# A change to a kernel

A Trainium2 kernel in Tile. Each change is traced through the code before it is run; then its result is given, and at the end why.

## The inputs

From the reference program:

~~~python
D_MODEL = 1024
BATCH = 1
SEQ = 512
DEPTH = 2
CHUNK = 64
N_A_LAYERS = DEPTH // 2
N_B_LAYERS = DEPTH - N_A_LAYERS
A_HEADS = 8
A_KEY_DIM = 128
A_VAL_DIM = D_MODEL // A_HEADS
A_FORGET_DIM = A_HEADS * A_KEY_DIM
A_IN_DIM = 2 * A_FORGET_DIM + 2 * D_MODEL
B_HEADS = 16
B_HEAD_DIM = D_MODEL // B_HEADS
B_DIM = B_HEADS * B_HEAD_DIM
B_PAST_CHUNKS = 8
B_BAND = (B_PAST_CHUNKS + 1) * CHUNK
REL_CLIP = 256
N_REL = REL_CLIP + CHUNK
FFN_DIM = -(-8 * D_MODEL // (3 * 256)) * 256
NORM_EPS = 1e-6
N_MOD = 6
MASK_VALUE = -1e30
MIN_FORGET = 1e-30
DEPTH_2 = 1
D_INNER = D_MODEL
M_WIDTH = D_INNER // 2
M_HEADS = 4
M_HEAD_DIM = M_WIDTH // M_HEADS
H_WIDTH = D_INNER - M_WIDTH
H_GROUPS = 8
HYENA_ORDER = 2
N_DIR = 2
CHUNK_2 = 128
FILTER_EMB = 33
FILTER_HIDDEN = 64
N_SIN = 3
DECAY_TARGET = 1e-2
FAST_DECAY_PCT = 0.3
SLOW_DECAY_PCT = 1.5
D_FF = 4 * D_MODEL
N_GATE = 2 * N_DIR * M_HEADS
EPS = 1e-6
OFF_MQ = 0
OFF_MK = OFF_MQ + M_WIDTH
OFF_HV = OFF_MK + M_WIDTH
def setup_inputs(seed=0):
    out = dict(first_inputs(seed))
    for name, value in second_inputs(seed + 1).items():
        if name != "x":
            out[name + "_2"] = value
    return out
def setup_inputs(seed=0):
    import zlib
    import numpy as np
    out = dict(_drawn_inputs(seed))
    spreads = {}
    factors = {'norm_mix': 6.774,
     'norm_ffn': 4.657,
     'a_out_norm': 7.838,
     'kv_norm': 8.0,
     'b_rel_bias': 2.927}
    for name, (base, spread) in spreads.items():
        noise = np.random.default_rng([zlib.crc32(name.encode()), seed]).standard_normal(out[name].shape)
        drawn = base * np.exp(spread * noise) if base else spread * noise
        out[name] = __import__('jax').numpy.asarray(drawn.astype(out[name].dtype))
    for name, factor in factors.items():
        out[name] = (out[name] * factor).astype(out[name].dtype)
    return out
~~~

## The kernel

This version passes the check below. Parts that the changes do not touch are left out, as marked.

~~~python
from contextlib import ExitStack, contextmanager
import numpy as np
import concourse.bass as bass
import concourse.tile as tile
from concourse import mybir
F32 = mybir.dt.float32
F32R = mybir.dt.float32r
U8 = mybir.dt.uint8
AF = mybir.ActivationFunctionType
ALU = mybir.AluOpType
PSUM = bass.MemoryType.PSUM
# ... lines 12 to 22 stand in the diff
ALL = slice(0, T)
HALF = (slice(0, 256), slice(256, 512))
TS8 = [slice(i * 128, i * 128 + 128) for i in range(8)]
TS = TS8[:4]
# ... lines 27 to 79 left out
def prep(inp):
# ... lines 81 to 83 left out
    mod = np.concatenate([a["mod_w"][0], a["kv_mod_w"], a["mod_w"][1]], axis=1)
# ... lines 85 to 114 left out
    qq, mm = np.arange(128)[:, None], np.arange(512)[None, :]
# ... lines 116 to 122 left out
    for blk, src in enumerate((0, 8, 4, 12)):
# ... lines 124 to 172 left out
        self.w, self.r, self.by = {}, {}, {}
        self.table = 0
        self.held = []
# ... lines 176 to 183 left out
        ps = dims[0][0] or 1
        lo = hi = ap.offset % ps
        for st, n in dims[1:]:
# ... lines 187 to 201 left out
        name, ps, lo, hi = g
# ... lines 203 to 249 left out
        for name, ps, lo, hi in op.ins + op.outs:
            w, by = self._arr(self.w, name, ps)[lo:hi], self._arr(self.by, name, ps)[lo:hi]
            s = max(s, (w - self.SAME[op.eng] * (by == code)).max())
        for name, ps, lo, hi in op.outs:
# ... lines 254 to 257 left out
        name, ps, lo, hi = self.region(ap)
# ... lines 259 to 261 left out
        for name, ps, lo, hi in op.ins:
            a = self._arr(self.r, name, ps)[lo:hi]
            np.maximum(a, end + op.hold, out=a)
        for name, ps, lo, hi in op.outs:
# ... lines 266 to 398 left out
    def tile(self, shape, dt, name=None, tag=None, bufs=1):
        if tag is None:
            return self.pool.tile(shape, dt, name=name)
        old = self.given.setdefault(tag, [])
        if len(old) >= bufs:
            self.plan.flush(old[-bufs])
        t = self.pool.tile(shape, dt, tag=tag, bufs=bufs, name=name)
        if len(old) >= bufs:
            self.plan.follow(old[-bufs], t)
        old.append(t.tensor.name)
        return t
# ... lines 410 to 426 left out
class Kern:
    def __init__(self, ctx, tc, I, out, stop=None):
        self.ctx, self.tc, self.I, self.out, self.stop = ctx, tc, I, out, stop
# ... lines 430 to 435 left out
        self.wp = pool("w")
        self.ps = pool("ps", space=PSUM)
# ... lines 438 to 441 left out
        self.uh = t([128, 8, T], F32R, name="uh")
        self.ul = t([128, 8, T], F32R, name="ul")
# ... lines 444 to 448 left out
        self.ident = t([128, 128], F32, name="ident")
# ... lines 450 to 460 left out
    def pool(self, name, **k):
        with self.tc.tile_pool(name=name, bufs=1, **k) as p:
# ... lines 463 to 469 left out
        for k in range(0, 8, 4):
            self.nc.sync.dma_start(out=self.h[:, k:k + 4, :], in_=xT[:, k:k + 4, :])
# ... lines 472 to 478 stand in the diff
            yield lambda: len(self.banks_free) >= n
        last = {i: float(self.plan.last_use(x)) if x else 0.0 for i, x in self.banks_free.items()}
        take = sorted(last, key=last.get)[:n]
        for i in take:
            del self.banks_free[i]
        yield last[take[-1]]
        out = []
        for i in take:
            b = self.ps.tile([128, T], F32, tag=f"b{i}", bufs=1, name=f"b{i}")
            self.bank_of[b.tensor.name] = i
            out.append(b)
        return out
    def free(self, *bs):
        for b in bs:
            self.banks_free[self.bank_of.pop(b.tensor.name)] = b.tensor.name
    def st(self):
        return self.ps.tile([128, T], F32, tag="st", bufs=1, name="st")
    def spawn(self, gen, prio=1, oprio=0):
        j = Job(gen, prio, oprio)
        self.jobs.append(j)
        return j
# ... lines 500 to 536 left out
        if not all(j.done for j in jobs):
# ... lines 538 to 554 left out
    def place(self, dt):
        i = min(self.places, key=lambda i: self.plan.last_use(self.places[i]) if self.places[i] else 0.0)
        del self.places[i]
        return self.wp.tile([128, 1024], dt, tag=f"w{i}", bufs=1, name="w"), i
    def give(self, t, i):
        self.places[i] = t.tensor.name
    def load(self):
        while self.n_dma < len(self.ent) and len(self.places) > 2 + self.reserve and len(self.raws) < RAW:
            kind, src, key = self.ent[self.n_dma]
# ... lines 564 to 569 left out
        for n, (kind, src, key) in enumerate(self.ent):
# ... lines 571 to 594 left out
        for _ in range(n):
# ... lines 596 to 609 left out
    def split(self, src, hi, lo):
        nc = self.nc
        nc.scalar.activation(out=hi, in_=src, func=AF.Copy)
        nc.vector.tensor_tensor(out=lo, in0=src, in1=hi.bitcast(F32), op=ALU.subtract)
    def mod_block(self, key, raw):
        nc = self.nc
        s, kc, jp = key
# ... lines 617 to 648 left out
    def mod(self, i):
        return self.mods[:, i * 8:i * 8 + 8]
    def mm3(self, ps, wh, wl, xh, xl, first, last):
        mm = self.nc.tensor.matmul
        mm(ps, lhsT=wh, rhs=xh, start=first, stop=False)
        mm(ps, lhsT=wh, rhs=xl, start=False, stop=False)
        mm(ps, lhsT=wl, rhs=xh, start=False, stop=last)
    def unit_mm(self, ps, u, off, kcs, xh, xl, sl, flag=None):
        hi, lo = u
        for i, kc in enumerate(kcs):
# ... lines 659 to 665 left out
        ps, = yield from self.banks(1)
# ... lines 667 to 729 left out
    def sq_add(self, src, acc, first, scale=1.0, eng=None):
# ... lines 731 to 740 left out
    def col(self, n=4):
        return self.tmp.tile([128, 8], F32, tag="col", bufs=8, name="col")[:, :n]
    def col_sums(self, acc, sl, sel=None):
        ps = self.st()
        sel = self.ones[:, 0:1] if sel is None else sel
        tiles, g = range(sl.start // 128, sl.stop // 128), sel.shape[1]
        for j, i in enumerate(tiles):
            self.nc.tensor.matmul(ps[:, j * g:j * g + g], lhsT=acc[:, TS[i]], rhs=sel, start=True, stop=True)
        return ps[:, :len(tiles) * g]
    def col_rsqrt(self, x, out, scale=1.0 / 1024):
        self.nc.scalar.activation(out=out, in_=x, func=AF.Sqrt, scale=scale, bias=self.eps)
        self.nc.vector.reciprocal(out, out)
    def spread(self, ps, col, groups=1):
        for j in range(col.shape[1] // groups):
# ... lines 755 to 761 stand in the diff
        self.col_rsqrt(self.col_sums(sq, ALL, sel), c, scale)
        yield [c]
        ps, = yield from self.banks(1)
        self.spread(ps, c, g)
        return ps
    def make_u(self, r, sl, s, b, uh, ul, pace=None):
        nc = self.nc
        n = sl.stop - sl.start
        prev = None
        for kc in range(9):
            if pace:
                yield "pace"
            t = None
            if kc < 8:
                t = self.t512()[:, :n]
                nc.vector.scalar_tensor_tensor(out=t, in0=self.h[:, kc, sl], scalar=s[:, kc:kc + 1],
                                               in1=r, op0=ALU.mult, op1=ALU.mult)
                nc.scalar.activation(out=uh[:, kc, sl], in_=t, func=AF.Identity, bias=b[:, kc:kc + 1])
            if prev is not None:
                nc.vector.scalar_tensor_tensor(out=ul[:, kc - 1, sl], in0=prev, scalar=b[:, kc - 1:kc],
                                               in1=uh[:, kc - 1, sl].bitcast(F32), op0=ALU.add, op1=ALU.subtract)
            prev = t
# ... lines 784 to 788 left out
        sl = HALF[half]
# ... lines 790 to 794 left out
        ps, = yield from self.banks(1)
# ... lines 796 to 815 left out
    def ffn(self, l, chains, g, after_norm, extra=None):
        nc = self.nc
        nxt = {}
# ... lines 819 to 824 left out
        for p, (c0, c1) in enumerate(FFN_PARTS):
            m0 = c0
            if p == 0:
                pss = yield from self.first_group([("fi", l, m) for m in (0, 22, 1, 23)], chains, self.uh, self.ul)
# ... lines 829 to 831 left out
            for m in range(m0, c1):
                pg = yield from self.full_unit(("fi", l, m), self.uh, self.ul)
                pu = yield from self.full_unit(("fi", l, m + 22), self.uh, self.ul)
                act(m - c0, pg, pu)
            keys = [("fo", l, p, mo) for mo in range(8)]
            if p < len(FFN_PARTS) - 1:
                yield from self.out_gemm(keys, range(c1 - c0), self.bh, self.bl, self.resid(g(), None))
                continue
            stats = self.t512("nacc", 1)
            def after(half):
# ... lines 842 to 847 stand in the diff
            mk8 = hp.tile([128, 8, 128], U8, name="mk8")
            for i in range(2):
                t = self.t512()
# ... lines 851 to 856 stand in the diff
                if h % 4 < 2:
                    return self.h[:, 4 * (h % 4) + "qfkg".index(n), :]
                return hp.tile([128, T], F32, tag=f"{n}{h % 4}", bufs=1, name=n)
            def ev_q(h, ps):
# ... lines 861 to 863 left out
                ev["q", h] = q
            def ev_z(h, ps):
# ... lines 866 to 868 left out
                nc.scalar.activation(out=k, in_=ps, func=AF.Sigmoid, scale=-1.0)
# ... lines 870 to 880 left out
            def do_v(pair):
                pss = yield from self.tok_pair("av", pair)
                if pair > 1:
                    yield from self.wait(*heads[:2 * pair - 2])
                if pair % 2:
                    vh = hp.tile([128, 4, 256], F32R, tag="vh", bufs=1, name="vh")
                    vl = hp.tile([128, 4, 256], F32R, tag="vl", bufs=1, name="vl")
                else:
                    vh, vl = (x[:, 6:8, :].rearrange("p a (b c) -> p (a b) c", b=2) for x in (self.bh, self.bl))
                for tt in range(4):
                    self.split(pss[tt][:, :256], vh[:, tt, :], vl[:, tt, :])
                self.free(*pss)
                ev["v", 2 * pair] = ev["v", 2 * pair + 1] = (vh, vl)
            pss = yield from self.first_group([("aq", 0), ("az", 0), ("ag", 0)], chains, self.uh, self.ul)
            ev_q(0, pss[0])
# ... lines 896 to 902 stand in the diff
                    if h > 3:
                        yield from self.wait(heads[h - 4])
# ... lines 905 to 911 stand in the diff
            yield from self.out_gemm([("aoA", m) for m in range(8)], range(5), self.bh, self.bl,
                                     self.resid(g1, None), flag="ao")
            yield from self.wait(*heads)
        return (yield from self.tail("aoB", g1, then_next))
    def tail(self, key, g1, then_next):
        stats = self.t512("nacc", 1)
        nxt = {}
        def after(half):
            nxt[half] = self.spawn(self.norm_half(stats, half, then_next), -1, -1)
        yield from self.proj_tail(key, (5, 6, 7), self.resid(g1, stats), after)
        return nxt
    def tok_pair(self, key, pair):
        mm = self.nc.tensor.matmul
        pss = None
        for half in range(2):
# ... lines 927 to 929 left out
            for i in range(4):
# ... lines 931 to 933 left out
                for tt in range(4):
                    ts, o = TS[tt], pss[tt][:, :256]
                    mm(o, lhsT=self.uh[:, kc, ts], rhs=hi[:, ws], start=kc == 0, stop=False)
                    mm(o, lhsT=self.uh[:, kc, ts], rhs=lo[:, ws], start=False, stop=False)
                    mm(o, lhsT=self.ul[:, kc, ts], rhs=hi[:, ws], start=False, stop=kc == 7)
            self.done(u)
        return pss
    def lower_bound(self, hp):
        nc = self.nc
        a = self.V("a_lb")
        sm = hp.tile([128, 8], F32, name="sm")
        lb = hp.tile([128, 8], F32, name="lb")
        oml = hp.tile([128, 8], F32, name="oml")
        nc.vector.tensor_tensor(out=sm, in0=a, in1=a, op=ALU.subtract)
        nc.scalar.activation(out=sm, in_=sm, func=AF.Exp)
        nc.vector.reciprocal(lb, sm)
        nc.vector.tensor_tensor(out=sm, in0=sm, in1=lb, op=ALU.mult)
# ... lines 951 to 957 stand in the diff
        vc = TS[h % 2]
        mm, tt = nc.tensor.matmul, nc.vector.tensor_tensor
        if h > 1:
            yield from self.wait(heads[h - 2])
        at = hp.tile([128, 4, 128], F32, tag="at", bufs=2, name="at")
        yield [q, k]
        ps, = yield from self.banks(1)
        for i in range(4):
            mm(ps[:, TS[i]], lhsT=k[:, TS[i]], rhs=q[:, TS[i]], start=True, stop=True)
        qf = q
        tt(out=qf, in0=q, in1=f, op=ALU.mult)
        tt(out=at, in0=ps.rearrange("p (i t) -> p i t", i=4), in1=self.ident.unsqueeze(1).to_broadcast([128, 4, 128]),
# ... lines 970 to 998 left out
        x = self.t512()[:, :384].rearrange("p (i t) -> p i t", i=3)
        tsc = nc.vector.tensor_scalar
        tsc(out=x[:, 0, :], in0=qf[:, TS[3]], scalar1=dt[:, 2:3], scalar2=None, op0=ALU.mult)
        tsc(out=x[:, 1, :], in0=qf[:, TS[2]], scalar1=dt[:, 1:2], scalar2=None, op0=ALU.mult)
        tsc(out=x[:, 2, :], in0=x[:, 0, :], scalar1=dt[:, 1:2], scalar2=None, op0=ALU.mult)
        yield [x]
        pa, pb = yield from self.banks(2)
        for ps, c, i, b in ((pa, 0, 0, qf[:, TS[1]]), (pa, 1, 0, x[:, 1, :]), (pa, 2, 0, x[:, 2, :]),
                            (pa, 3, 2, qf[:, TS[3]]), (pb, 0, 1, qf[:, TS[2]]), (pb, 1, 1, x[:, 0, :])):
            mm(ps[:, TS[c]], lhsT=k[:, TS[i]], rhs=b, start=True, stop=True)
        if not self.rows_free:
# ... lines 1010 to 1028 stand in the diff
        for i in range(4):
            c0 = min(i * 128, 256)
            self.mm3(po[:, c0:], vh[:, i, vc], vl[:, i, vc], rows[i][0], rows[i][1], i == 0, i == 3)
        self.rows_free = True
        sq = self.t512("hs", 2)
        nc.scalar.activation(out=sq, in_=po, func=AF.Square)
        yield [sq]
        pr = yield from self.token_rms(sq, 1.0 / 128)
        r = self.t512("hs", 2)
        nc.scalar.activation(out=r, in_=pr, func=AF.Copy)
        self.free(pr)
        tt(out=r, in0=po, in1=r, op=ALU.mult)
        self.free(po)
        nc.vector.scalar_tensor_tensor(out=r, in0=r, scalar=self.V("a_out_norm", 0), in1=g, op0=ALU.mult, op1=ALU.mult)
        if h > 5:
            yield from self.wait(heads[h - 1])
        self.split(r, self.bh[:, h, :], self.bl[:, h, :])
        self.flags.add(("ao", h))
    def tok_major(self, key, nhalf, xh, xl, evict):
        mm = self.nc.tensor.matmul
# ... lines 1049 to 1064 left out
    def attention(self, ukv, chains, mix1, g1, then_next):
# ... lines 1066 to 1070 left out
        def kev(p, ps):
            for e, t in enumerate((self.bh, self.bl)):
                a, c = slice(64 * e, 64 * e + 64), slice(64 - 64 * e, 128 - 64 * e)
                self.split(ps[a, :], t[a, p, :], t[c, p, :])
# ... lines 1075 to 1078 left out
        mj = self.spawn(mix1(), 0)
# ... lines 1080 to 1082 left out
        yield from self.tok_major("kv", 2, ukh, ukl, lambda c, tt, ps: nc.scalar.activation(
            out=v[:, tt, c * 512:c * 512 + 512], in_=ps, func=AF.Copy))
        yield from self.wait(mj)
# ... lines 1086 to 1091 stand in the diff
                    b = self.t512("hs", 2)
                    nc.gpsimd.dma_start(out=b, in_=self.I["rbias"][h])
                    bias[h] = b
            load_bias(0)
            load_bias(1)
            heads = []
            for p in range(8):
                ps = yield from self.full_unit(("bq", p), self.uh, self.ul)
                if p:
                    yield from self.flag("scored", 2 * p - 1)
                for e in range(2):
                    sl = slice(64 * e, 64 * e + 64)
                    for r in (sl, slice(64 - 64 * e, 128 - 64 * e)):
                        nc.scalar.activation(out=qz[e][0][r, :], in_=ps[sl, :], func=AF.Copy, scale=0.125)
                    nc.vector.scalar_tensor_tensor(out=qz[e][1][sl, :], in0=ps[sl, :], scalar=0.125,
                                                   in1=qz[e][0][sl, :].bitcast(F32), op0=ALU.mult, op1=ALU.subtract)
                self.free(ps)
# ... lines 1109 to 1122 stand in the diff
        if h >= 2:
            yield from self.flag("transposed", h - 2)
        k, rows_e = (self.bh, self.bl)[e][:, p, :], slice(64 * e, 64 * e + 64)
        b = bias.pop(h)
        pr = [ap.tile([128, (j + 1) * 128], F32, tag=f"p{j}", bufs=2, name="pr") for j in range(4)]
        st = ap.tile([128, 16], F32, tag="st", bufs=3, name="st")
        mx, sm = st[:, 0:4], st[:, 4:8]
        for j in (3, 2, 1, 0):
            w = (j + 1) * 128
            n = max(w, 256)
            yield [qz[0], qz[1], k, b]
            ps, = yield from self.banks(1)
            mm(ps[:, :n], lhsT=qz[0][:, TS[j]], rhs=k[:, :n], start=True, stop=False)
            mm(ps[:, :n], lhsT=qz[1][rows_e, TS[j]], rhs=k[rows_e, :n], start=False, stop=True)
            nc.vector.tensor_tensor_reduce(out=pr[j], in0=ps[:, :w], in1=b[:, 512 - w:], scale=1.0, scalar=-3e38,
# ... lines 1138 to 1140 left out
        load_bias(h + 2)
        nc.vector.tensor_scalar(out=st[:, 8:12], in0=mx, scalar1=-1.0, scalar2=None, op0=ALU.mult)
        for j in (3, 2, 1, 0):
# ... lines 1144 to 1172 stand in the diff
        po, = yield from self.banks(1)
        for i in range(4):
            c0 = min(i * 128, 256)
            w = vs[:, i, :, :].rearrange("p x d -> p (x d)")
            mm(po[:, c0:], lhsT=w, rhs=rows[i][0], start=i == 0, stop=False)
            mm(po[:, c0:], lhsT=w, rhs=rows[i][1], start=False, stop=i == 3)
        self.flags.add(("pv", h))
        o = pair["o"]
        a, c = slice(64 * e, 64 * e + 64), slice(64 - 64 * e, 128 - 64 * e)
        nc.scalar.activation(out=o[a, :], in_=po[c, :], func=AF.Copy)
        nc.vector.tensor_tensor(out=o[a, :], in0=po[a, :], in1=o[a, :], op=ALU.add)
        self.free(po)
        if e == 1:
            self.split(o, self.bh[:, p, :], self.bl[:, p, :])
            self.flags.add(("bo", p))
    def filters(self, fp):
        nc, I = self.nc, self.I
        mm = nc.tensor.matmul
        pos = fp.tile([33, T], F32, name="pos")
        fw = fp.tile([128, 256 + 2048], F32, name="fw")
        win = fp.tile([128, 4, T], F32, name="win")
        fb = fp.tile([1, 1024], F32, name="fb")
# ... lines 1195 to 1201 left out
        def gen():
            sml = self.small
            ts, stt = nc.vector.tensor_scalar, nc.vector.scalar_tensor_tensor
            abh, abl = (x[:, 4:8, :].rearrange("p (o x) t -> p o x t", o=2) for x in (self.uh, self.ul))
# ... lines 1206 to 1217 stand in the diff
                    ts(out=k, in0=a, scalar1=0.15915494309189535, scalar2=12582912.0, op0=ALU.mult, op1=ALU.add)
                    ts(out=k, in0=k, scalar1=-12582912.0, scalar2=None, op0=ALU.add)
                    for cst in (6.28125, 0.0019353071795864769):
# ... lines 1221 to 1223 left out
                cur = nxt
                if i == 0:
                    w4 = fw[:, 256:].rearrange("p (d o c) -> p d o c", d=2, o=2)
                    for o in range(2):
                        for x in range(2):
                            t = self.t512()
# ... lines 1230 to 1242 left out
            def impulse(o, x):
                for lt in range(4):
# ... lines 1245 to 1258 left out
                    self.split(t, self.bh[:, 4 * x + lt, :], self.bl[:, 4 * x + lt, :])
                if o and x:
                    self.flags.add(("impulses",))
            def spectrum(o, x):
                for kt in range(2):
                    eo = []
                    for par in range(2):
                        yield [self.bl[:, 4 * x + 2 * par + 1, :], dft[x][1]]
                        ps, = yield from self.banks(1)
                        for i in range(2):
                            lt = 2 * par + i
                            c = slice(lt * 256 + kt * 128, lt * 256 + kt * 128 + 128)
# ... lines 1271 to 1277 stand in the diff
                        a, b, op = e, eo[1], ALU.subtract
                        if s == 0:
                            op = ALU.add
# ... lines 1281 to 1313 left out
        ps, = yield from self.banks(1)
# ... lines 1315 to 1317 left out
        for kc in range(8):
# ... lines 1319 to 1335 left out
        tt = nc.vector.tensor_tensor
        held = yield from self.borrow(4, F32R)
# ... lines 1338 to 1407 left out
    def group_norm(self, src, out, scale, w, sel=None):
        nc = self.nc
        sq = self.t512()
        nc.scalar.activation(out=sq, in_=src, func=AF.Square)
        yield [sq]
        r = yield from self.token_rms(sq, scale, sel)
        nc.vector.scalar_tensor_tensor(out=out, in0=src, scalar=w, in1=r, op0=ALU.mult, op1=ALU.mult)
        self.free(r)
    def mixed(self, src, kc):
        self.split(src, self.bh[:, kc, :], self.bl[:, kc, :])
        self.flags.add(("wo", kc))
    def gate_rows(self, mp, ps):
        nc = self.nc
        tt = nc.vector.tensor_tensor
        R = lambda n: mp.tile([64, T], F32, name=n)
        e, F = self.t512()[:64, :], self.t512()[:64, :]
        gs = self.t512()
# ... lines 1425 to 1431 stand in the diff
        nc.scalar.activation(out=e, in_=e, func=AF.Ln, bias=self.ones[:64, 0:1])
        nc.vector.scalar_tensor_tensor(out=x, in0=x, scalar=0.0, in1=e, op0=ALU.min, op1=ALU.subtract)
        one = self.ones[:, 0:1]
        dirs = ((slice(0, 32), slice(None)), (slice(32, 64), slice(None, None, -1)))
        for pr, rv in dirs:
            nc.vector.tensor_tensor_scan(out=F[pr, rv], data0=one[pr, :].to_broadcast([32, T]), data1=x[pr, rv],
# ... lines 1438 to 1455 stand in the diff
        S = ml.tile([128, 4, T], F32, tag="S", bufs=1, name="S")
        for i in range(4):
            yield [qk[1], qk[3]]
            ps, = yield from self.banks(1)
            self.mm3(ps, qk[2][:, TS[i]], qk[3][:, TS[i]], qk[0], qk[1], True, True)
            nc.scalar.activation(out=S[:, i, :], in_=ps, func=AF.Copy)
            self.free(ps)
        self.flags.add(("S", hh))
        hs = [ml.tile([128, T], F32, tag=f"hs{d}", bufs=1, name="hs") for d in range(2)]
# ... lines 1465 to 1485 stand in the diff
                dg = t[:, 0:128] if d == 0 else t[:, w - 128:w]
                sg = 1 if d == 0 else -1
                nc.gpsimd.affine_select(out=dg, in_=dg, pattern=[[sg, 128]], compare_op=ALU.is_ge, fill=0.0, base=0,
                                        channel_multiplier=-sg)
                tt(out=t[:, :w], in0=t[:, :w], in1=S[:, i, c0:c0 + w], op=ALU.mult)
                o = c0 - p0
                self.split(t[:, :w], rh[:, o:o + w], rl[:, o:o + w])
                rows.append((i, p0, wp, rh, rl))
            self.free(ab)
            yield [rl]
            if pd is None:
                pd, po = yield from self.banks(2)
            else:
                po, = yield from self.banks(1)
# ... lines 1500 to 1512 left out
        tt(out=dn, in0=dn, in1=self.gE, op=ALU.max)
# ... lines 1514 to 1527 left out
        tt(out=hs[0], in0=hs[0], in1=hs[1], op=ALU.add)
        tt(out=hs[0], in0=hs[0], in1=og, op=ALU.mult)
        yield from self.group_norm(hs[0], out, 1.0 / 128, self.V("mln", hh))
    def second(self, chains):
# ... lines 1532 to 1536 left out
        for sl in HALF:
# ... lines 1538 to 1543 left out
        with self.pool("m2") as mp:
# ... lines 1545 to 1562 left out
            heads = []
            def finish(hh, held):
                yield from self.wait(heads[hh])
                yield from self.flag("conv", 1, 3)
                t, i = held
                self.mixed(t[:, 512 * (hh % 2):512 * (hh % 2) + 512], hh)
                if hh % 2:
                    self.give(t, i)
# ... lines 1571 to 1576 stand in the diff
                    if hh:
                        yield from self.flag("S", hh - 1)
                    qk = [ml.tile([128, T], F32R, tag=f"qk{i}", bufs=1, name="qk") for i in range(4)]
                    sc = 128.0 ** -0.5
                    for x, ps in ((0, qps), (1, kps)):
                        t = self.t512()
                        self.conv_evict(4 * x + hh, ps, t)
                        nc.scalar.activation(out=t, in_=t, func=AF.Silu)
                        if x == 0:
                            self.split(t, qk[0], qk[1])
                        else:
                            nc.scalar.activation(out=qk[2], in_=t, func=AF.Copy, scale=sc)
                            nc.vector.scalar_tensor_tensor(out=qk[3], in0=t, scalar=sc, in1=qk[2].bitcast(F32),
                                                           op0=ALU.mult, op1=ALU.subtract)
                    if hh % 2 == 0:
# ... lines 1592 to 1594 left out
                        vh = ml.tile([128, 4, 256], F32R, tag="vh", bufs=1, name="vh")
                        vl = ml.tile([128, 4, 256], F32R, tag="vl", bufs=1, name="vl")
                        for i in range(4):
                            s = self.rT[:, i:i + 1]
                            nc.scalar.activation(out=vh[:, i, :], in_=pss[i][:, :256], func=AF.Copy, scale=s)
                            nc.vector.scalar_tensor_tensor(out=vl[:, i, :], in0=pss[i][:, :256], scalar=s,
                                                           in1=vh[:, i, :].bitcast(F32), op0=ALU.mult, op1=ALU.subtract)
                        self.free(*pss)
                    ps = yield from unit(("mo", hh))
                    if heads:
                        yield from self.wait(heads[-1])
                    og = self.t512("hs", 2)
                    nc.vector.tensor_tensor(out=og, in0=ps, in1=self.rr, op=ALU.mult)
                    self.free(ps)
                    nc.scalar.activation(out=og, in_=og, func=AF.Sigmoid)
# ... lines 1610 to 1616 stand in the diff
                        self.spawn(gates(1), 3)
                yield from self.wait(gen)
                zst.close()
                yst = ExitStack()
                y = yst.enter_context(self.pool("yp", side="right")).tile([128, 8, T], F32, name="y")
                ev = lambda m, ps, sl: nc.scalar.activation(out=y[:, m, sl], in_=ps, func=AF.Copy)
                yield from self.out_gemm([("woA", m) for m in range(8)], (4, 5, 6, 7, 0), self.bh, self.bl, ev, flag="wo")
# ... lines 1624 to 1626 left out
    def mlp(self, y):
        nc, tc = self.nc, self.tc
        tt, stt = nc.vector.tensor_tensor, nc.vector.scalar_tensor_tensor
        with self.pool("mlp") as pp:
# ... lines 1631 to 1635 left out
            nxt = {}
# ... lines 1637 to 1669 left out
            for p, (c0, c1) in enumerate(MLP_PARTS):
# ... lines 1671 to 1684 left out
                def ev(m, ps, sl):
# ... lines 1686 to 1691 left out
                def fin_half(half):
                    sl = HALF[half]
                    yield [st1[:, sl]]
                    c, hs = self.col(2), slice(2 * half, 2 * half + 2)
# ... lines 1696 to 1712 left out
        I = self.I
# ... lines 1714 to 1737 left out
        for p, (c0, c1) in enumerate(MLP_PARTS):
# ... lines 1739 to 1742 left out
        I = self.I
        e = []
        for p, (c0, c1) in enumerate(FFN_PARTS):
# ... lines 1746 to 1754 left out
    def main(self):
        nc, tc, I = self.nc, self.tc, self.I
# ... lines 1757 to 1782 left out
        def to_ffn(l):
            def then(sl, r, c):
                if l not in cols:
                    cols[l] = self.scale_cols(self.mod(4 if l == 0 else 12), self.V(f"norm_ffn{l}"), f"s_ffn{l}")
                yield from self.make_u(r, sl, cols[l], self.mod(3 if l == 0 else 11), self.uh, self.ul, PACE)
            return then
        chains = yield from self.hgrn(first, self.mod(2), to_ffn(0))
# ... lines 1790 to 1796 left out
        ukh = pool.tile([128, 8, T], F32R, name="ukh")
        ukl = pool.tile([128, 8, T], F32R, name="ukl")
        keep = {}
# ... lines 1800 to 1811 stand in the diff
        if self.dbg("ffn0"):
            return
        self.modst.close()
        chains = yield from self.attention((ukh, ukl, ukp), chains, mix1, self.mod(10), to_ffn(1))
# ... lines 1816 to 1832 left out
        nc, tc, I = self.nc, self.tc, self.I
# ... lines 1834 to 1860 left out
def body(tc, I, out, stop=None):
# ... lines 1862 to 1881 left out
~~~

## The check

Each version is built for the chip and then run in the instruction-level simulator with its race detector on. The run must end, and the outputs must be finite and agree with the reference within bounds. A version can fail by a data race, a semaphore race, a deadlock, NaN or inf, wrong values, a read of memory that it has not written, or a refusal by the build. The simulator fills memory that was never written with NaN and refuses most reads of bytes that still belong to an earlier tile. Tile gives a tile its slot at its first write; tiles of one tag take their slots in the order in which the code first writes them, while other ready work may be reordered; a deadlock over slots is found when the kernel is built.

## Change 1, to the kernel above

~~~diff
--- before.py
+++ after.py
@@ -12,11 +12,12 @@
 T = 512
 NC8 = 8
 PLACES = 15
-RAW = 4
+RAW = 3
 LOW = 2
+TB = 5
 SQP = 0
 FO, FO2, MP = -1, -1, 0
-PATIENCE = 150.0
+PATIENCE = 300.0
 HORIZON = 0.0
 HP, HO = 2, 0
 PACE = 2500.0
@@ -472,7 +473,7 @@
     def V(self, name, i=None):
         a, b = VEC[name]
         return self.vec[:, a:b] if i is None else self.vec[:, a + i:a + i + 1]
-    def t512(self, tag="t", bufs=4, dt=F32, n=T):
+    def t512(self, tag="t", bufs=TB, dt=F32, n=T):
         return self.tmp.tile([128, n], dt, tag=tag, bufs=bufs, name=tag)
     def banks(self, n):
         if len(self.banks_free) < n:
@@ -755,7 +756,10 @@
             n = 128 // groups
             for g in range(groups):
                 c = col[:, j * groups + g:j * groups + g + 1].to_broadcast([128, n])
-                self.nc.tensor.matmul(ps[g * n:g * n + n, TS[j]], lhsT=c, rhs=self.ident, start=True, stop=True)
+                if groups == 1:
+                    self.nc.tensor.transpose(ps[:, TS[j]], c, self.ident)
+                else:
+                    self.nc.tensor.matmul(ps[g * n:g * n + n, TS[j]], lhsT=c, rhs=self.ident, start=True, stop=True)
     def token_rms(self, sq, scale, sel=None):
         g = 1 if sel is None else sel.shape[1]
         c = self.col(4 * g)
@@ -842,6 +846,14 @@
                 nxt[half] = self.spawn(self.norm_half(stats, half, after_norm), -1, -1)
             yield from self.out_gemm(keys, range(c1 - c0), self.bh, self.bl, self.resid(g(), stats, extra), after, 3)
         return nxt
+    def triangle(self, pool):
+        rows = []
+        for i in range(4):
+            c0 = min(i * 128, 256)
+            rows.append([pool.tile([128, T - c0], F32R, name=f"r{x}{i}") for x in "hl"])
+        for x in rows[3]:
+            self.nc.vector.memset(x[:, 0:128].bitcast(F32), 0.0)
+        return rows
     def hgrn(self, chains, g1, then_next):
         nc, tc = self.nc, self.tc
         with self.pool("hg") as hp:
@@ -851,6 +863,7 @@
                 nc.gpsimd.dma_start(out=t, in_=self.I["masks"][:, i * T:i * T + T])
                 nc.vector.tensor_copy(mk8[:, 4 * i:4 * i + 4, :].rearrange("p l t -> p (l t)"), t)
             lb, oml = self.lower_bound(hp)
+            rows = self.triangle(hp)
             ev = {}
             heads = []
             def buf(n, h):
@@ -896,7 +909,7 @@
             ev_z(0, pss[1])
             ev_g(0, pss[2])
             yield from do_v(0)
-            heads.append(self.spawn(self.hgrn_head(hp, mk8, 0, ev, heads)))
+            heads.append(self.spawn(self.hgrn_head(hp, mk8, 0, ev, heads, rows)))
             for h in range(1, 8):
                 for n, e in (("aq", ev_q), ("az", ev_z), ("ag", ev_g)):
                     ps = yield from self.full_unit((n, h), self.uh, self.ul)
@@ -905,7 +918,7 @@
                     e(h, ps)
                 if h % 2 == 0:
                     yield from do_v(h // 2)
-                heads.append(self.spawn(self.hgrn_head(hp, mk8, h, ev, heads)))
+                heads.append(self.spawn(self.hgrn_head(hp, mk8, h, ev, heads, rows)))
             yield from self.wait(*heads[:6])
             self.load_x()
             yield from self.flag("mod", 1)
@@ -951,7 +964,7 @@
         nc.vector.tensor_tensor(out=lb, in0=sm, in1=sm, op=ALU.subtract)
         nc.vector.tensor_scalar(out=oml, in0=lb, scalar1=-1.0, scalar2=1.0, op0=ALU.mult, op1=ALU.add)
         return lb, oml
-    def hgrn_head(self, hp, mk8, h, ev, heads):
+    def hgrn_head(self, hp, mk8, h, ev, heads, rows):
         nc = self.nc
         q, f, k, g = (ev.pop((n, h)) for n in "qfkg")
         vh, vl = ev.pop(("v", h))
@@ -1010,19 +1023,13 @@
             yield lambda: self.rows_free
         self.rows_free = False
         off = [pa[:, 0:384], pb[:, 0:256], pa[:, 384:512], None]
-        rows = []
         for i in range(4):
             c0 = min(i * 128, 256)
-            rh = hp.tile([128, T - c0], F32R, tag=f"rh{i}", bufs=1, name="rh")
-            rl = hp.tile([128, T - c0], F32R, tag=f"rl{i}", bufs=1, name="rl")
-            if i == 3:
-                nc.vector.memset(rh[:, 0:128].bitcast(F32), 0.0)
-                nc.vector.memset(rl[:, 0:128].bitcast(F32), 0.0)
+            rh, rl = rows[i]
             dg = slice(i * 128 - c0, i * 128 - c0 + 128)
             self.split(at[:, i, :], rh[:, dg], rl[:, dg])
             if i < 3:
                 self.split(off[i], rh[:, (i + 1) * 128 - c0:], rl[:, (i + 1) * 128 - c0:])
-            rows.append((rh, rl))
         self.free(pa, pb)
         yield [rl]
         po, = yield from self.banks(1)
@@ -1086,6 +1093,7 @@
         ukpool.close()
         with self.pool("at") as ap:
             qz = [[ap.tile([128, T], F32R, name=f"qz{e}{x}") for x in range(2)] for e in range(2)]
+            rows = self.triangle(ap)
             bias = {}
             def load_bias(h):
                 if h < 16:
@@ -1109,14 +1117,14 @@
                 pair = {}
                 for e in range(2):
                     h = 2 * p + e
-                    heads.append(self.spawn(self.att_head(ap, h, qz[e], v, bias, load_bias, pair)))
+                    heads.append(self.spawn(self.att_head(ap, h, qz[e], v, bias, load_bias, pair, rows)))
             yield from self.flag("mod", 5)
             yield from self.out_gemm([("boA", m) for m in range(8)], range(5), self.bh, self.bl,
                                      self.resid(g1, None), flag="bo")
             yield from self.wait(*heads)
         vst.close()
         return (yield from self.tail("boB", g1, then_next))
-    def att_head(self, ap, h, qz, v, bias, load_bias, pair):
+    def att_head(self, ap, h, qz, v, bias, load_bias, pair, rows):
         nc = self.nc
         mm = nc.tensor.matmul
         p, e = h // 2, h % 2
@@ -1144,29 +1152,26 @@
             nc.scalar.activation(out=pr[j], in_=pr[j], func=AF.Exp, bias=st[:, 8 + j:9 + j], accum_out=sm[:, j:j + 1])
         yield [pr[0], sm]
         nc.vector.reciprocal(st[:, 12:16], sm)
-        for j in range(4):
+        for j in range(3):
             nc.vector.tensor_scalar(out=pr[j], in0=pr[j], scalar1=st[:, 12 + j:13 + j], scalar2=None, op0=ALU.mult)
+        nc.scalar.activation(out=pr[3], in_=pr[3], func=AF.Copy, scale=st[:, 15:16])
         yield [pr[3]]
         if h:
             yield from self.flag("pv", h - 1)
-        rows = []
         for i in range(4):
             c0 = min(i * 128, 256)
-            rh = ap.tile([128, T - c0], F32R, tag=f"rh{i}", bufs=1, name="rh")
-            rl = ap.tile([128, T - c0], F32R, tag=f"rl{i}", bufs=1, name="rl")
+            rh, rl = rows[i]
             ps, = yield from self.banks(1)
             for j in range(i, 4):
                 nc.tensor.transpose(ps[:, (j - i) * 128:(j - i + 1) * 128], pr[j][:, TS[i]], self.ident)
             o0 = i * 128 - c0
-            if i == 3:
-                nc.vector.memset(rh[:, 0:128].bitcast(F32), 0.0)
-                nc.vector.memset(rl[:, 0:128].bitcast(F32), 0.0)
             self.split(ps[:, :512 - i * 128], rh[:, o0:], rl[:, o0:])
             self.free(ps)
-            rows.append((rh, rl))
         self.flags.add(("transposed", h))
         vs = ap.tile([128, 4, 2, 64], F32R, tag="vs", bufs=1, name="vs")
-        self.split(v[:, :, h * 64:h * 64 + 64], vs[:, :, 0, :], vs[:, :, 1, :])
+        vv = v[:, :, h * 64:h * 64 + 64]
+        nc.scalar.activation(out=vs[:, :, 0, :], in_=vv, func=AF.Copy)
+        nc.gpsimd.tensor_tensor(out=vs[:, :, 1, :], in0=vv, in1=vs[:, :, 0, :].bitcast(F32), op=ALU.subtract)
         if e == 0:
             pair["o"] = self.t512("nacc", 1)
         yield [rl, vs]
@@ -1206,12 +1211,12 @@
             cur = pos
             for i in range(3):
                 kk, n = 33 if i == 0 else 64, 128 if i == 2 else 64
-                nxt = fp.tile([n, T], F32, tag=f"a{i}", bufs=1, name="a")
+                nxt = fp.tile([128, T], F32, tag=f"a{i % 2}", bufs=1, name="a")
                 for sl in HALF:
                     yield [cur[:, sl], fw]
                     ps, = yield from self.banks(1)
                     mm(ps[:n, :256], lhsT=fw[:kk, i * 64:i * 64 + n], rhs=cur[:kk, sl], start=True, stop=True)
-                    a, k = nxt[:, sl], self.t512()[:n, :256]
+                    a, k = nxt[:n, sl], self.t512()[:n, :256]
                     ts(out=a, in0=ps[:n, :256], scalar1=sml[:n, i:i + 1], scalar2=sml[:n, 3 + i:4 + i],
                        op0=ALU.add, op1=ALU.mult)
                     self.free(ps)
@@ -1271,7 +1276,7 @@
                             self.mm3(ps, dft[x][0][:, c], dft[x][1][:, c], self.bh[:, 4 * x + lt, :],
                                      self.bl[:, 4 * x + lt, :], i == 0, i == 1)
                         eo.append(ps)
-                    e = self.t512()
+                    e = fp.tile([128, T], F32, tag="e", bufs=1, name="e")
                     nc.scalar.activation(out=e, in_=eo[0], func=AF.Copy)
                     for s in range(2):
                         d = fp.tile([128, T], F32, tag="d", bufs=3, name="d")
@@ -1425,7 +1430,7 @@
         tt(out=gs, in0=ps, in1=self.rr, op=ALU.mult)
         self.free(ps)
         nc.scalar.activation(out=gs, in_=gs, func=AF.Identity, bias=self.small[:, 6:7])
-        x, self.gA, self.gE = self.t512("hs", 2)[:64, :], R("gA"), R("gE")
+        x, gA, self.gE = self.t512("hs", 2)[:64, :], self.t512("hs", 2)[:64, :], R("gE")
         nc.scalar.activation(out=x, in_=gs[64:128, :], func=AF.Copy)
         nc.scalar.activation(out=e, in_=x, func=AF.Abs)
         nc.scalar.activation(out=e, in_=e, func=AF.Exp, scale=-1.0)
@@ -1438,18 +1443,19 @@
                                          initial=0.0, op0=ALU.mult, op1=ALU.add)
         tt(out=x, in0=gs[0:64, :], in1=F, op=ALU.subtract)
         for pr, rv in dirs:
-            nc.vector.tensor_tensor_scan(out=self.gA[pr, rv], data0=x[pr, rv], data1=x[pr, rv], initial=0.0,
+            nc.vector.tensor_tensor_scan(out=gA[pr, rv], data0=x[pr, rv], data1=x[pr, rv], initial=0.0,
                                          op0=ALU.max, op1=ALU.max)
-        tt(out=self.gE, in0=F, in1=self.gA, op=ALU.add)
+        tt(out=self.gE, in0=F, in1=gA, op=ALU.add)
         nc.scalar.activation(out=self.gE, in_=self.gE, func=AF.Exp, scale=-1.0)
-        self.aT = mp.tile([128, 4, 64], F32, name="aT")
-        yield [x]
-        p2 = self.st()
-        for b in range(4):
-            nc.tensor.transpose(p2[:, b * 64:b * 64 + 64], x[:, TS[b]], self.ident[:64, :64])
-        nc.vector.tensor_copy(self.aT.rearrange("p b r -> p (b r)"), p2[:, :256])
+        self.aT, self.gT = (mp.tile([128, 4, 64], F32, name=n) for n in ("aT", "gT"))
+        for src, out in ((x, self.aT), (gA, self.gT)):
+            yield [src]
+            p2 = self.st()
+            for b in range(4):
+                nc.tensor.transpose(p2[:, b * 64:b * 64 + 64], src[:, TS[b]], self.ident[:64, :64])
+            nc.vector.tensor_copy(out.rearrange("p b r -> p (b r)"), p2[:, :256])
         self.flags.add(("rows",))
-    def mlstm_head(self, ml, hh, qk, vh, vl, og, out):
+    def mlstm_head(self, ml, wts, hh, qk, vh, vl, og, out):
         nc = self.nc
         mm, tt = nc.tensor.matmul, nc.vector.tensor_tensor
         vc = TS[hh % 2]
@@ -1465,21 +1471,17 @@
         pd = None
         for d in range(2):
             r = 32 * d + hh
-            sel = self.ident[:64, r:r + 1].to_broadcast([64, 128])
-            yield [self.gA]
+            yield [self.gT]
             ab, = yield from self.banks(1)
-            mm(ab, lhsT=sel, rhs=self.gA, start=True, stop=True)
+            self.spread(ab, self.gT[:, :, r])
             rows = []
             for n, i in enumerate((0, 1, 2, 3) if d == 0 else (3, 2, 1, 0)):
                 w = 512 - n * 128
                 wp = max(w, 256)
                 c0, p0 = (512 - w, 512 - wp) if d == 0 else (0, 0)
-                rh = ml.tile([128, wp], F32R, tag=f"rh{n}", bufs=1, name="rh")
-                rl = ml.tile([128, wp], F32R, tag=f"rl{n}", bufs=1, name="rl")
+                rh, rl = wts[n]
                 if wp > w:
-                    zc = slice(0, 128) if d == 0 else slice(128, 256)
-                    nc.vector.memset(rh[:, zc].bitcast(F32), 0.0)
-                    nc.vector.memset(rl[:, zc].bitcast(F32), 0.0)
+                    rh, rl = (x[:, 128 * d:128 * d + 256] for x in wts[n])
                 t = self.t512()
                 nc.scalar.activation(out=t[:, :w], in_=ab[:, c0:c0 + w], func=AF.Exp, scale=-1.0,
                                      bias=self.aT[:, i, r:r + 1])
@@ -1571,6 +1573,10 @@
                     self.load()
             ends = []
             with self.pool("ml") as ml:
+                wts = [[ml.tile([128, w], F32R, name=f"w{x}{i}") for x in "hl"] for i, w in enumerate((512, 384, 256, 384))]
+                for x in wts[3]:
+                    for z in (0, 256):
+                        nc.vector.memset(x[:, z:z + 128].bitcast(F32), 0.0)
                 for hh in range(4):
                     qps = yield from unit(("wc", hh))
                     kps = yield from unit(("wc", 4 + hh))
@@ -1610,7 +1616,7 @@
                     if hh % 2 == 0:
                         held, = yield from self.borrow(1, F32)
                     out = held[0][:, 512 * (hh % 2):512 * (hh % 2) + 512]
-                    heads.append(self.spawn(self.mlstm_head(ml, hh, qk, vh, vl, og, out)))
+                    heads.append(self.spawn(self.mlstm_head(ml, wts, hh, qk, vh, vl, og, out)))
                     ends.append(self.spawn(finish(hh, held)))
                     if hh == 0:
                         yield from gates(0)
@@ -1800,12 +1806,15 @@
         def to_kv(sl, r, c):
             if "s" not in keep:
                 keep["s"] = self.scale_cols(self.mod(7), self.V("kv_norm"), "s_kv")
-                keep["r"] = pool.tile([128, T], F32, name="r")
-            nc.scalar.activation(out=keep["r"][:, sl], in_=r, func=AF.Copy)
+                keep["c"] = pool.tile([128, 4], F32, name="kc")
+            nc.vector.tensor_copy(keep["c"][:, sl.start // 128:sl.stop // 128], c)
             yield from self.make_u(r, sl, keep["s"], self.mod(6), ukh, ukl, PACE)
         def mix1():
             s = self.scale_cols(self.mod(9), self.V("norm_mix1"), "s_mix1")
-            yield from self.make_u(keep["r"], ALL, s, self.mod(8), self.uh, self.ul, PACE)
+            ps, = yield from self.banks(1)
+            self.spread(ps, keep["c"])
+            yield from self.make_u(ps, ALL, s, self.mod(8), self.uh, self.ul, PACE)
+            self.free(ps)
         chains = yield from self.ffn(0, chains, lambda: self.mod(5), to_kv)
         yield from self.flag("mod", 6)
         yield from self.wait(*chains.values())
~~~

### Trace

1. The hunks, in order.
- Constants: `RAW` 4→3, new `TB = 5`, `PATIENCE` 150→300; `t512` defaults to `bufs=TB`, so tag "t" has five 2 KiB slots.
- `spread`: for `groups == 1`, `tensor.transpose` replaces the matmul.
- `triangle`: persistent rows `rh0..rl3`, zeros in row 3; used by `hgrn_head` and `att_head`.
- `att_head`: `pr[3]` scaled on ScalarE; the low part of `vs` subtracted on GpSimd.
- `filters`: tags a0, a1, a0; `e` moves to `fp`, tag "e".
- `gate_rows`: `gA` moves to tag "hs"; new `gT` beside `aT`.
- `mlstm_head`: `spread` from `gT`; persistent `wts` with a 384-wide last pair.
- `to_kv`/`mix1`: the column `keep["c"]` is kept instead of `keep["r"]`, and re-spread into a bank.

2. `TB` and space. The default `bufs=TB` is evaluated at the `def`, and `TB` is a module global above it. Tag "t" grows by 2048 bytes per partition. Tile allocations are left out of the print, so no total can be formed. In `filters`, three 2 KiB tags become two and `e` adds one: net 0. In the mLSTM phase `gA` goes (-2048), `gT` comes (+4·64·4 = 1024), and the last `wts` pair grows by 2·128·4 = 1024: net 0. `keep["r"]` goes, replaced by 16 bytes. The remaining growth is the single "t" slot.

3. `RAW = 3`. `load` runs while `len(self.raws) < RAW`. Would a consumer need four raws at once? The consuming lines (564 to 609) are left out. The printed consumers ask for units one by one, and nothing printed names four raws.

4. `spread`. `c` is `[128,128]`, column j broadcast with step 0. The old product was out[m,n] = sum over k of c[k,m]·ident[k,n] = col[n]. The transpose is `in.T @ identity`, the same value. Both operands are F32 in SBUF and the output is F32 PSUM, so the rule that a transpose writes the input dtype uncast holds. The Trainium skill's PSUM page says a PE transpose of 1- or 2-byte elements clears the bank's bits and overwrites; does this F32 one hurt an open group? The target is a fresh bank that takes disjoint 128-column writes, none accumulating. No group is open there.

5. `triangle` in `hgrn`. Widths are 512, 384, 256, 256. Trip i=0: `dg` 0:128, then `off[0]` (384 wide) to 128:512. i=1: c0=128, `dg` 0:128, `off[1]` (256) to 128:384. i=2: c0=256, `dg` 0:128, `off[2]` to 128:256. i=3: c0=256, `dg` 128:256, with 0:128 zeroed once by `memset(x[:, 0:128]...)`. Every byte read by `po[:, c0:]` is written, and no later head touches the zeros. Does head h+1 overwrite rows whose matmuls are not yet traced? `yield lambda: self.rows_free` holds it, and `self.rows_free = True` follows the four `mm3` calls; the framework orders the write after those reads.

6. `triangle` in attention. i=3: o0 = 384-256 = 128 and the split is 128 wide; the zeros remain. i=2: o0=0, 256 wide. i=0: 512 wide. Ordering: `flag("pv", h - 1)` stands before the writes, and the flag is set after head h-1's last matmul on the rows. The names `rh0`.. do not meet the printed tags `p{j}`, `st`, `vs` or `qz..`.

7. `pr[3]` on ScalarE: Copy with `scale=st[:, 15:16]`, a per-partition pointer. `reciprocal(st[:, 12:16], sm)` writes column 15 first, and j=3 used 12+3 = 15 before. Same value, and scale pointers are legal for an ACTIVATE.

8. GpSimd subtract. All operands (`vv`, `vs`) are in SBUF, so the ban on PSUM is not met. `vs[:, :, 0, :]` is written by the activation immediately before, a cross-engine dependency the framework waits on. The partitions are the same in inputs and output, so no Q7 core reads another's share. The F32R output from GpSimd is new; the Trainium skill does not say it is refused, and the view has the same bytes as F32.

9. `filters`. i=0 writes a0[:64], i=1 reads `cur[:64]` and writes a1[:64], i=2 reads a1[:64] and writes all of a0. The third tile shares a slot with the first; are reads of the first still to come? Both halves' matmuls of i=1 are traced before i=2's tile, and `cur` is then a1. `yield [cur[:, sl], fw]` names unwritten partitions 64 to 127, but it is a timing hint; the matmul uses `cur[:kk, sl]`. Lines 1221 to 1223 are left out; `a` and `k` keep their shapes through `nxt[:n, sl]`. `e` with one slot: both `s` uses finish before the next `e` in code order.

10. `gate_rows`. `x` and `gA` take both "hs" slots. Question: can `og` hold a slot whose release needs `gT`, making a cycle? `og` of head 0 lives to that head's end, which needs `gT`. If `gate_rows` came after `og`, `gA` would wait on it. The caller is left out, in a region that can only be 1545-1562 or 1592-1594, and both precede `og`'s allocation in the text. With x and gA first, `og` 0 follows x; x is released by its transposes, which need only the "st" bank and `ident`. `og` 1 comes after `wait(heads[-1])`. No cycle from printed lines.

11. `gT` contents. `transpose(p2[:, b*64:...], src[:, TS[b]], ident[:64,:64])` gives gT[t,b,r] = gA[r,128b+t]. `self.gT[:, :, r]` has shape [128,4], so `spread` fills ab[:,128b+t] with gA[r,·], as before. Is `gT` ready when read? It is assigned before the first yield, and its copy precedes `flags.add(("rows",))`. No printed line waits on "rows"; `aT`, read a few lines later in the head, already needed `gate_rows` to have run.

12. `wts`. n=0: 512, n=1: 384, n=2: 256, all fully written. n=3, d=0: view 0:256, p0=256, c0=384, o=128, so data goes to 128:256 and zeros sit at 0:128. d=1: view 128:384, o=0, so data goes to 128:256 and zeros sit at 256:384. The two directions share the data block and keep both zero blocks. d=1's writes come after d=0's matmuls in one generator, and heads are serial by `wait(heads[-1])`.

The loop name `z` in `second` rebinds any outer `z`; whether the left-out lines use one is not visible.

13. `to_kv` and `mix1`. `c` fills 0:2 for half 0 and 2:4 for half 1, provided `norm_half` passes its two-column rsqrt (its lines are left out; `fin_half` shows `self.col(2)`). Both chains are waited on before `attention`, so all four columns are written before `spread`. `make_u` then has h in SBUF and r in PSUM: one PSUM tensor input, legal on VectorE. The bank is held until `self.free(ps)` after all nine trips; `mix1` waits on no one who needs that bank, so others only wait longer. `ukpool.close()` comes after `wait(mj)`.

14. Weighing. No printed line yields a certain fault. The riskiest new access is the shared 384-wide `wts[3]`, closed by `x[:, 128 * d:128 * d + 256]` with o=128 or 0; next is `gA` in "hs", whose caller is unseen. The forecast is that the version passes, with residual doubt on space, the F32R GpSimd output and the left-out callers.

Verdict before the run: it passes the check (chance of passing: 77 in 100).

### Result

The version passed the check.

## Why change 1 passed

A near version deadlocked:

~~~text
DeadlockException: Deadlock detected!
Tile wts_12170 (needed by I-12174, InstMemset from kernel.py::393) is waiting for a slot of tag 'wts' (without tag= or offset=, a tile's tag is its name) of pool 'ml' (bufs=1); all of that tag's slots are held by wts_12169.
If the tiles on a line above must be live at the same time, raise bufs= for their tag or give some of them another tag.
  line 1879, in kernel: with _tile.TileContext(nc) as tc:
~~~

From that version to this one (the hunks that bear on the fault; 9 others are left out):

~~~diff
--- before.py
+++ after.py
@@ -1478,5 +1482,5 @@
                 rh, rl = wts[n]
                 if wp > w:
-                    rh, rl = wts[3 + d]
+                    rh, rl = (x[:, 128 * d:128 * d + 256] for x in wts[n])
                 t = self.t512()
                 nc.scalar.activation(out=t[:, :w], in_=ab[:, c0:c0 + w], func=AF.Exp, scale=-1.0,
@@ -1570,8 +1574,8 @@
             ends = []
             with self.pool("ml") as ml:
-                wts = [[ml.tile([128, w], F32R, name="wts") for _ in range(2)] for w in (512, 384, 256, 256, 256)]
-                for d in range(2):
-                    for x in wts[3 + d]:
-                        nc.vector.memset(x[:, d * 128:d * 128 + 128].bitcast(F32), 0.0)
+                wts = [[ml.tile([128, w], F32R, name=f"w{x}{i}") for x in "hl"] for i, w in enumerate((512, 384, 256, 384))]
+                for x in wts[3]:
+                    for z in (0, 256):
+                        nc.vector.memset(x[:, z:z + 128].bitcast(F32), 0.0)
                 for hh in range(4):
                     qps = yield from unit(("wc", hh))
~~~

The `wts` tiles are the easiest place to break: eight tiles of pool `ml` are allocated before the head loop and must all stay live while every head rewrites and reads them. The pool helper passes `bufs=1`, and no `tag=` is given, so by the rule in the message each tile's tag is its name. The line `name=f"w{x}{i}"` with `x in "hl"` and `i` from 0 to 3 gives eight names, so eight tags with one slot each.

The near version gave all ten tiles `name="wts"`, so ten live tiles shared one slot. Its message names `wts_12170`, needed by the memset `I-12174`, and `wts_12169` as holder. These are likely the two tiles of `wts[3]`: the first memset takes the only slot, and later heads still read that tile, so it cannot be released before the second memset. No run shows that numbering.

`triangle` is safe for the same reason, with `name=f"r{x}{i}"`.

The merged last pair also keeps its values: `x[:, 128 * d:128 * d + 256]` puts data at 128:256 for both directions, beside zeros at 0:128 for `d` = 0 and 256:384 for `d` = 1. Each head rewrites only the data block.

The trace in hindsight. Step 12 decided the values: views, data block and zeros recount correctly. No step asked which tag the eight `wts` tiles take; step 6 compared names only for the attention rows, so the slot risk stayed open.

Step 3 is false: "The printed consumers ask for units one by one". The printed `first_group` calls ask for three keys in `hgrn` and four in `ffn`. Whether those hold raws is in left-out lines.

Step 10 rested on the left-out caller of `gate_rows`, and step 13 on left-out `norm_half`. The pass settles, for build and simulator, the doubts about space, `RAW = 3`, the "hs" slots and the F32R output on GpSimd; a chip run is not run.

To carry over. When per-iteration tiles become persistent tiles made in a comprehension, in a pool with `bufs=1` and without `tag=`, check that every tile live at the same time has its own name.
